# A change to a kernel

A Trainium2 kernel in raw Bass. Each change is traced through the code before it is run; then its result is given, and at the end why.

## The inputs

From the reference program:

~~~python
D_MODEL = 1024
BATCH = 1
SEQ = 256
DEPTH = 1
GRID_W = 64
CTX_LEN = 256
HG_HEADS = 4
HG_DK = 128
HG_DV = 128
GLA_HEADS = 4
GLA_DK = 64
GLA_DV = 128
GLA_GATE_RANK = 16
GLA_GATE_NORM = 16.0
HG_KW = HG_HEADS * HG_DK
HG_VW = HG_HEADS * HG_DV
GLA_KW = GLA_HEADS * GLA_DK
GLA_VW = GLA_HEADS * GLA_DV
D_MIX = HG_VW + GLA_VW
CHUNK = 64
PEER_HEADS = 8
PEER_NKEYS = 128
PEER_EXPERTS = PEER_NKEYS * PEER_NKEYS
PEER_DQ = 256
PEER_TOPK = 16
PEER_BLOCK = 128
ALPHA = (2.0 * DEPTH) ** 0.25
BETA = (8.0 * DEPTH) ** -0.25
EPS = 1e-6
LB_FLOOR = 1e-30
IN_SPLITS = (HG_KW, HG_KW, HG_KW, HG_VW, HG_VW, GLA_KW, GLA_KW, GLA_VW, GLA_VW, GLA_GATE_RANK, GLA_GATE_RANK)
D_IN = sum(IN_SPLITS)
IN_SPLIT_POINTS = [int(p) for p in np.cumsum(IN_SPLITS)[:-1]]
DEPTH_2 = 2
Q_BLOCK = 128
D_MIX_2 = D_MODEL
LRU_WIDTH = D_MIX_2 // 2
LRU_BLOCKS = 8
LRU_BLOCK_W = LRU_WIDTH // LRU_BLOCKS
CONV_W = 4
RG_C = 8.0
ATTN_WIDTH = D_MIX_2 - LRU_WIDTH
DIFF_HEADS = 4
DIFF_DH = DIFF_VDIM // 2
def setup_inputs(seed=0):
    out = dict(first_inputs(seed))
    for name, value in second_inputs(seed + 1).items():
        if name != "x":
            out[name + "_2"] = value
    return out
def setup_inputs(seed=0):
    import zlib
    import numpy as np
    out = dict(_drawn_inputs(seed))
    spreads = {}
    factors = {'ctx': 3.005,
     'c_ctx': 3.117,
     'b_ada': 3.127,
     'b_gk': 8.0,
     'hg_norm': 8.0,
     'gla_norm': 8.0,
     'ln1_g_2': 3.965,
     'ln2_g_2': 2.983,
     'gate_a_b_2': 8.0,
     'gate_x_b_2': 8.0,
     'lam_q1_2': 8.0,
     'lam_k1_2': 4.793,
     'lam_k2_2': 3.232,
     'subln_g_2': 8.0,
     'final_g_2': 2.889}
    for name, (base, spread) in spreads.items():
        noise = np.random.default_rng([zlib.crc32(name.encode()), seed]).standard_normal(out[name].shape)
        drawn = base * np.exp(spread * noise) if base else spread * noise
        out[name] = __import__('jax').numpy.asarray(drawn.astype(out[name].dtype))
    for name, factor in factors.items():
        out[name] = (out[name] * factor).astype(out[name].dtype)
    return out
~~~

## The kernel

This version passes the check below. Parts that the changes do not touch are left out, as marked.

~~~python
import math
from contextlib import ExitStack
import numpy as np
import concourse.bass as bass
from concourse import mybir
F32 = mybir.dt.float32
F32R = mybir.dt.float32r
I32 = mybir.dt.int32
U32 = mybir.dt.uint32
BF16 = mybir.dt.bfloat16
ALU = mybir.AluOpType
ACT = mybir.ActivationFunctionType
AX = mybir.AxisListType
P = 128
D = 1024
C = D // P
N = 256
# ... lines 18 to 40 left out
EXPERTS = 8
MORE = 3
WIDE = 2048
ROUNDS = EXPERTS + MORE
FAR = 1.0e6
DH = 64
# ... lines 47 to 54 left out
    at, out = 0, {}
# ... lines 56 to 63 left out
        self.sem = sem
        self.base = 0
    def at(self, k):
        return self.base + k
# ... lines 68 to 70 left out
    def __init__(self, eng, count, start=0):
        self.eng, self.count, self.k, self.start = eng, count, 0, start
# ... lines 73 to 82 left out
        self.bank = [ctx.enter_context(nc.psum_tensor(f"bank{i}", [P, 512], F32)) for i in range(8)]
# ... lines 84 to 88 left out
    def sb(self, ctx, name, shape, dt=F32):
        return ctx.enter_context(self.nc.sbuf_tensor(name, shape, dt))
    def count(self, name):
        if name not in self.counts:
            self.counts[name] = self.spare.pop() if self.spare else Count(self.ctx.enter_context(self.nc.semaphore(name)))
        return self.counts[name]
# ... lines 95 to 98 left out
        for count, k in reached:
# ... lines 100 to 145 left out
class Halver:
    def __init__(self, core, ctx, name, places=None):
        self.core = core
# ... lines 149 to 157 left out
        core, u = self.core, place % U
# ... lines 159 to 163 left out
        core, slot = self.core, self.core.slot[place % U]
# ... lines 165 to 169 left out
    def products(self, pe, place, i, out, high, low, opens=None, whole=True):
        core, nc = self.core, self.core.nc
        opens = opens if opens is not None else lambda c: c == 0
        pe.wait_ge(self.hi_ready.sem, self.hi_ready.at(place + 1) + i * 4)
        for c in range(C):
            nc.tensor.matmul(out(c), self.tile_hi[:, place % 2, c, :], high(c), start=opens(c), stop=False, skip_group_check=not whole)
            last = nc.tensor.matmul(out(c), self.tile_hi[:, place % 2, c, :], low(c), start=False, stop=False, skip_group_check=not whole)
        last.then_inc(self.hi_used.sem, 1)
        pe.wait_ge(self.lo_ready.sem, self.lo_ready.at(place + 3) + i * 4)
        for c in range(C):
            last = nc.tensor.matmul(out(c), self.tile_lo[:, place % 2, c, :], high(c), start=False,
                                    stop=(whole and c == C - 1), skip_group_check=not whole)
        last.then_inc(core.tiles_used.sem, 1)
# ... lines 183 to 261 left out
def norm_in(core, x, n, out, centre, groups, xc, sq, work):
# ... lines 263 to 266 left out
    mean, var, std, rstd = core.bank[4], core.bank[5], work[:, 0], work[:, 1]
# ... lines 268 to 319 left out
    shifted.passed(sum(C for g in groups if g[3] is not None))
def kernel_program(nc, a):
    with ExitStack() as ctx:
        core = Core(nc, ctx)
        vec = core.sb(ctx, "vec", [P, NVEC])
        const = core.sb(ctx, "const", [P, 4, P])
        core.avg = core.sb(ctx, "avg", [P, P])
        core.avg_head = core.sb(ctx, "avg_head", [P, P])
        core.zeros = core.sb(ctx, "zeros", [P, P])
        core.vcols = lambda name: vec[:, COLS[name][0]:COLS[name][0] + COLS[name][1]]
        core.col = lambda name, j: vec[:, COLS[name][0] + j:COLS[name][0] + j + 1]
        core.ident = const[:, 0, :]
        core.rot = const[:, 1, :]
        core.iota = const[:, 2, :]
        core.before = const[:, 3, :]
        core.x1 = core.sb(ctx, "x1", [P, C, N])
        core.mod = core.sb(ctx, "mod", [P, 48, 2])
        core.mod2 = core.sb(ctx, "mod2", [P, DEPTH_2 * 48, 1])
        core.c2s = core.sb(ctx, "c2s", [P, C, 1])
        core.gain = core.sb(ctx, "gain", [P, DEPTH_2, 2, C])
        core.rate = core.sb(ctx, "lru_rate", [P, DEPTH_2, 2, 4])
        first_mixer(core, a, vec, const)
        retrieval(core, a)
        core.h = core.sb(ctx, "h", [P, C, N])
# ... lines 344 to 352 left out
def front(core, ctx, a, vec, const):
# ... lines 354 to 360 left out
    def at(name, kb, shape, dt=F32):
        return nc.alloc_sbuf_tensor_at(name, shape, dt, offset=arena + int(kb * KB))
# ... lines 363 to 462 left out
    with nc.Block() as block:
# ... lines 464 to 516 left out
        def _(act):
# ... lines 518 to 590 left out
            def key_turned(k):
                i, d, half = k // 4, k // 2 % 2, k % 2
# ... lines 593 to 922 left out
        def _(pe):
# ... lines 924 to 991 left out
            def turn_keys(k):
                i, d, half = k // 4, k // 2 % 2, k % 2
# ... lines 994 to 1138 left out
        self.core, self.x, self.out, self.gain, self.shift = core, x, out, gain, shift
        self.mean, self.var = (b[:, 0:N] for b in banks)
        self.xc, self.sq = ctx_sb(f"{name}_centred", [P, C, N]), ctx_sb(f"{name}_squares", [P, C, N])
        self.std, self.rstd = (ctx_sb(f"{name}_{part}", [P, N]) for part in ("std", "rstd"))
# ... lines 1143 to 1145 left out
        ins = self.core.nc.tensor.matmul(self.mean, self.core.avg[:], self.x[:, c, :], start=(c == 0), stop=(c == C - 1))
# ... lines 1147 to 1150 left out
        ins = self.core.nc.tensor.matmul(self.var, self.core.avg[:], self.sq[:, c, :], start=(c == 0), stop=(c == C - 1))
# ... lines 1152 to 1173 left out
        for count, k in ((self.mean_ready, 1), (self.centred, C), (self.squared, C), (self.var_ready, 1), (self.std_ready, 1), (self.inverted, 1),
                         (self.scaled, C), (self.shifted, C)):
# ... lines 1176 to 1178 left out
    place = [32.0]
# ... lines 1180 to 1373 left out
    for count, k in ((loaded, 16), (late_loaded, 16 * (C - U)), (doubled, C), (used, SPLIT), (free, SPLIT), (added, C),
                     (lead_made, C + 1), (lead_scaled, U), (lead_summed, 2 * U), (lead_shifted, U), (rated, 2)):
# ... lines 1376 to 1393 left out
        sb = lambda name, shape, dt=F32: core.sb(ctx, name, shape, dt)
# ... lines 1395 to 1420 left out
def choose(core, a, split, qt, keys, picked, stage, early, within):
# ... lines 1422 to 1425 left out
    at, names = 0, {}
    sets = []
    for tt in range(2):
        at = next(places)
# ... lines 1430 to 1439 left out
        core.count(x) for x in ("keys_loaded", "keys_scored", "choose_vector_steps", "choice_exp", "choice_ready",
                                "choice_turned", "choice_kept", "scores_kept"))
# ... lines 1442 to 1450 left out
    with nc.Block() as block:
# ... lines 1452 to 1510 left out
        def _(dve):
# ... lines 1512 to 1518 left out
            def pick(tt, s, s_rest, v, vi, vif, cand, cand_rest, top, pos, rc, rcf, last_row, abf, hit, out, tot):
# ... lines 1520 to 1617 left out
    for count, k in ((scored, 8), (own, n_own.pop()), (scores_kept, 8), (expd, 2), (ready, 4), (turned, 2), (kept, 2), (used, TE), (geled, TE)):
# ... lines 1619 to 1739 left out
def experts(core, ctx, a, weights, split, side, early):
# ... lines 1741 to 1765 left out
    with nc.Block() as block:
# ... lines 1767 to 1810 left out
        def _(pe):
# ... lines 1812 to 1844 left out
            def round_(j, rows=(None, None)):
                for w in range(2):
                    if rows[w] is not None:
                        add_rows(rows[w])
                    pe.wait_ge(geled.sem, geled.at(w + 1) + j * 2)
                    dot(1 + 2 * w, j + B0, 1 - w)
                    pe.wait_ge(weighed.sem, weighed.at(E + w + 1) + j * 2)
                    add(2 + 2 * w, j + B0, w)
# ... lines 1853 to 1882 left out
        def _(act):
# ... lines 1884 to 1889 left out
            def round_(j):
                for w in range(2):
                    act.wait_ge(used.sem, used.at(E + 2 * w) + j * 4)
                    act.wait_ge(weighed.sem, weighed.at(E + w - 1) + j * 2)
                    gelu(w)
                    act_to_high(w, E + w, j * 2)
                    high(2 + 2 * w, j + B0)
                    high(3 + 2 * w, j + B0)
# ... lines 1898 to 1941 left out
        def _(dve):
# ... lines 1943 to 1951 left out
            def early_weigh(q, g=0):
                k, part = q // 4 % 2, q % 4
# ... lines 1954 to 1974 left out
            def round_(j, tiles=((), ()), g=0):
                for w in range(2):
                    dve.wait_ge(geled.sem, geled.at(w + 2) + j * 2)
                    weigh(w, E + w, act_g[:, w, :], j * 2 + (E + w), j * 2)
                    if tiles[w]:
                        add_tile(tiles[w][0], g)
                    dve.wait_ge(used.sem, used.at(E + 2 * w - 1) + j * 4)
                    act_to_low(w, E + w, j * 2)
                    lower(2 + 2 * w, j + B0)
                    if len(tiles[w]) == 2:
                        add_tile(tiles[w][1], g)
                    lower(3 + 2 * w, j + B0)
# ... lines 1987 to 2049 left out
        sb = lambda name, shape, dt=F32: core.sb(ctx, name, shape, dt)
# ... lines 2051 to 2075 left out
    def __init__(self, core, ctx, name, x, out, gain, shift, bank, room, halver=None, split=None, splits=0, rstd=None):
        self.core, self.x, self.out, self.gain, self.shift, self.var = core, x, out, gain, shift, bank[:, 0:N]
        self.halver, self.split, self.splits = halver, split, splits
        self.sq = room[:, 0:C, :]
        self.std = core.sb(ctx, f"{name}_std", [P, N])
        self.rstd = rstd if rstd is not None else core.sb(ctx, f"{name}_rstd", [P, N])
# ... lines 2082 to 2088 left out
        ins = self.core.nc.tensor.matmul(self.var, self.core.avg[:], self.sq[:, c, :], start=(c == 0), stop=(c == C - 1))
# ... lines 2090 to 2131 left out
        for count, k in ((self.squared, C), (self.var_ready, 1), (self.std_ready, 1), (self.inverted, 1), (self.scaled, C),
                         (self.shifted, C if self.split is None else 0)):
# ... lines 2134 to 2140 left out
        self.core = core
# ... lines 2142 to 2155 left out
        for count, k in ((self.made, C + 1), (self.rated, rated), (self.scaled, LEAD), (self.summed, summed)):
# ... lines 2157 to 2159 left out
        self.core, self.x, self.first, self.gate, self.products, self.lead, self.shift = core, x, first, gate, products, lead, shift
# ... lines 2161 to 2190 left out
class FromExperts:
    def __init__(self, core, x, first, room, rates, lead, shift, pos):
        self.core, self.x, self.first, self.lead, self.shift, self.pos = core, x, first, lead, shift, pos
# ... lines 2194 to 2201 left out
    def part(self, tt, half):
        return self.by_token[:, tt, 512 * half:512 * half + 512], self.core.bank[4 + 2 * tt + half][:, :]
    def tensor(self, pe, leading):
        core, nc = self.core, self.core.nc
        for half in range(2):
# ... lines 2207 to 2225 left out
        core, nc, x = self.core, self.core.nc, self.x
        for half in range(2):
# ... lines 2228 to 2283 left out
        core, nc = self.core, self.core.nc
# ... lines 2285 to 2291 left out
    def scalar(self, act):
        core, nc, x = self.core, self.core.nc, self.x
        for half in range(2):
# ... lines 2295 to 2307 left out
        for c in range(C):
            act.wait_ge(self.scaled.sem, self.scaled.at(c + 1))
            nc.scalar.activation(self.first.sq[:, c, :], x[:, c, :], ACT.Square, bias=self.beta[:, c:c + 1]).then_inc(self.first.squared.sem, 1)
    def passed(self):
        for count, k in ((self.kept_0, 2), (self.kept_1, 2), (self.turned, 4), (self.joined, C), (self.mean_ready, 1), (self.centred, C), (self.squared, C),
                         (self.var_ready, 1), (self.rooted, 1), (self.inverted, 1), (self.scaled, C), (self.moved, C), (self.gained, 5), (self.rated, 3),
                         (self.rate_steps, 3)):
# ... lines 2315 to 2318 left out
        self.core, self.a, self.cos, self.sin, self.hide, self.lam = core, a, cos, sin, hide, lam
        sb = lambda name, shape, dt=F32: core.sb(ctx, name, shape, dt)
# ... lines 2321 to 2376 left out
def mix_layer(core, ctx, a, l, x, mods, cos, sin, hide, lam, next_tiles, router, split, halver, after_rstd):
# ... lines 2378 to 2401 left out
    first = NormParts(core, ctx, f"before_{l}", x, h, core.gain[:, l, 0], mods(0), core.bank[5 if l == 0 else 3], z)
# ... lines 2403 to 2439 left out
    with nc.Block() as block:
# ... lines 2441 to 2463 left out
        def _(pe):
# ... lines 2465 to 2492 left out
            def tile(n):
# ... lines 2494 to 2503 left out
                elif w < 16:
                    for c in range(C):
                        if n == LEAD:
                            pe.wait_ge(first.shifted.sem, first.shifted.at(c + 1))
# ... lines 2508 to 2644 left out
        def _(act):
            def tile_high(k):
# ... lines 2647 to 2652 left out
                nc.scalar.activation(tile_hi(k), core.slot[u][:], ACT.Copy).then_inc(high_made.sem, 1)
            def next_high(n):
                u = n % U
                act.wait_ge(core.landed[u].sem, core.landed[u].at(16 * (T // U + 1 + n // U)))
                nc.scalar.activation(next_hi[n], core.slot[u][:], ACT.Copy).then_inc(halver.hi_ready.sem, 1)
            def activations_high(first_chunk, last_chunk):
                for c in range(first_chunk, last_chunk):
                    nc.scalar.activation(split.high[:, c, :], h[:, c, :], ACT.Copy).then_inc(halver.moving_split.sem, 1)
# ... lines 2661 to 2680 left out
            act.wait_ge(first.shifted.sem, first.shifted.at(C))
# ... lines 2682 to 2720 left out
            for g in range(H):
                act.wait_ge(flipped.sem, flipped.at(g + 1))
                nc.scalar.activation(pt[:, g], core.bank[g][:, :].rearrange("p (k n) -> p k n", n=N), ACT.Copy).then_inc(flip_kept.sem, 1)
# ... lines 2724 to 2732 left out
            if ahead:
# ... lines 2734 to 2738 left out
                nc.scalar.activation(g_high[:, :, N:N + 2], shift_twice, ACT.Copy).then_inc(gained_high.sem, 1)
                for n in range(U, AHEAD):
                    next_high(n)
                for c in range(C):
                    act.wait_ge(out_added.sem, out_added.at(c + 1))
                    nc.scalar.activation(g_high[:, c, 0:N], x[:, c, :], ACT.Copy, scale=second.gain[:, c:c + 1]).then_inc(gained_high.sem, 1)
# ... lines 2745 to 2916 left out
def feed_forward(core, ctx, gu, down, next_tiles, split, halver, rstd):
# ... lines 2918 to 2927 left out
    with nc.Block() as block:
# ... lines 2929 to 2941 left out
        def _(pe):
# ... lines 2943 to 2947 left out
            def down_part(i, u):
                pe.wait_ge(ready.sem, ready.at(u + 1) + i * U)
                if isinstance(i, int):
                    part = lambda t: t[:, i * U + u, :]
                else:
                    part = lambda t: t[:, bass.ds(i * U + u, 1), :].rearrange("p o n -> p (o n)")
# ... lines 2954 to 2965 left out
        def _(act):
# ... lines 2967 to 2969 left out
            def round_(place, i, before, here):
                for u in range(U):
                    halver.high(act, place + u, i)
                    if u == 1 and before is not None:
                        silu(1, before)
                    if u == 3 and here:
                        silu(0, i)
# ... lines 2977 to 2988 left out
        def _(dve):
# ... lines 2990 to 2998 left out
            def round_(place, i, before, here):
                for u in range(U):
                    halver.lower(dve, place + u, i)
                    if u == 1 and before is not None:
                        hidden(1, before)
                    if u == 3 and here:
                        hidden(0, i)
            def rescale():
# ... lines 3007 to 3010 left out
                for u, out in enumerate((turned_on[:], up[:])):
                    nc.vector.tensor_tensor(out, core.bank[4 + u][:, 0:N], rstd[:], ALU.mult).then_inc(rescaled.sem, 1)
# ... lines 3013 to 3039 left out
        core.landed[u].passed(16 * R)
def routed_feed_forward(core, ctx, a, x, gate):
# ... lines 3042 to 3048 stand in the diff
    by_expert = sb("logits_by_expert", [EXPERTS, N])
# ... lines 3050 to 3056 stand in the diff
    last_added, end_squared, end_var, end_rooted, end_inverted, end_scaled, stored = (core.count(x) for x in (
        "last_added", "end_squared", "end_variance", "end_rooted", "end_inverted", "end_scaled", "end_stored"))
    M = P
# ... lines 3060 to 3062 left out
    def load_gate_up(sp, u, w, t, half):
        sp.dma_start(wide[u][:].rearrange("p (t n) -> p t n", t=4), gu[w, bass.ds(t, 4), :, 512 * half:512 * half + 512].rearrange("t p n -> p t n"))            .then_inc(wide_landed[u].sem, 16)
    def load_down(sp, u, t):
        sp.dma_start(wide[u][:].rearrange("p (t n) -> p t n", t=2), down[bass.ds(t, 2)].rearrange("t p n -> p t n")).then_inc(wide_landed[u].sem, 16)
    def first_loads(sp):
        for u in range(U):
            load_gate_up(sp, u, u // 2, 0, u % 2)
# ... lines 3070 to 3081 stand in the diff
    hi_ready, lo_ready, used = core.count("wide_high_ready"), core.count("wide_low_ready"), core.count("wide_used")
    silued, hid_made, turned, hid_high, hid_ready = (core.count(n) for n in (
        "moe_silu", "moe_hidden", "moe_hidden_turned", "moe_hidden_high", "moe_hidden_low"))
# ... lines 3085 to 3094 stand in the diff
    def expert_of(eng, k):
        return eng.value_load(table[0:1, bass.ds(k, 1)], min_val=0, max_val=EXPERTS - 1)
    with nc.Block() as block:
        @block.sync
        def _(sp):
            def load(k, e, start):
                for n in range(start, T):
                    sp.wait_ge(lo_ready.sem, lo_ready.at(n - U + 1) + k * T)
                    if n < T1:
                        load_gate_up(sp, n % U, n % 4 // 2, e * FT + 4 * (n // 4), n % 2)
                    else:
                        load_down(sp, n % U, e * FT + 2 * (n - T1))
# ... lines 3107 to 3113 stand in the diff
                sp.dma_start(a["out"][:, 2 * part:2 * part + 2, :], core.h[:, 2 * part:2 * part + 2, :]).then_inc(stored.sem, 16)
            sp.wait_ge(stored.sem, stored.at(64))
        @block.tensor
        def _(pe):
            by_tile = lambda b: core.bank[b][:, :].rearrange("p (t m) -> p t m", t=4)
            def products(k, n, out, high, low, opens, closes):
                hi, lo = w_hi[n % NB], w_lo[n % NB]
                if n < T1:
                    part = lambda t, s: t[:, :, s * P:s * P + P]
                else:
                    part = lambda t, s: t[:, s, :].rearrange("p (t m) -> p t m", t=4)
                order = (0, 2, 1, 3) if n == T - 1 else (0, 1, 2, 3)
                pe.wait_ge(hi_ready.sem, hi_ready.at(n + 1) + k * T)
                for s in order:
                    nc.tensor.matmul(out(s), high(s), part(hi, s), start=s in opens, stop=False, skip_group_check=True)
                    nc.tensor.matmul(out(s), low(s), part(hi, s), start=False, stop=False, skip_group_check=True)
                pe.wait_ge(lo_ready.sem, lo_ready.at(n + 1) + k * T)
                for s in order:
                    last = nc.tensor.matmul(out(s), high(s), part(lo, s), start=False, stop=s in closes, skip_group_check=True)
                    if n == T - 1 and s == 2:
# ... lines 3134 to 3154 stand in the diff
                        nc.tensor.matmul(out, y_hi[:, m * P:m * P + P], back[:, :], start=True, stop=False)
                        last = nc.tensor.matmul(out, y_lo[:, m * P:m * P + P], back[:, :], start=False, stop=True)
                    last.then_inc(scattered.sem, 1)
            def turn(k, j):
                pe.wait_ge(hid_made.sem, hid_made.at(j + 1) + k * J)
                if j < 2 and not isinstance(k, int):
                    pe.wait_ge(added.sem, added.at(8) + k * C)
                elif j >= 2:
                    pe.wait_ge(hid_ready.sem, hid_ready.at(j - 1) + k * J)
# ... lines 3164 to 3177 stand in the diff
                    for j in range(4):
                        tt, c = q // 2, 4 * (q % 2) + j
                        last = nc.tensor.transpose(core.bank[4 + q][:, j * P:j * P + P], core.h[:, c, tt * P:tt * P + P], core.ident)
# ... lines 3181 to 3189 left out
            nc.tensor.matmul(core.bank[2][:, 0:EXPERTS], core.before, chosen[:, 0, :], start=True, stop=True)
            nc.tensor.matmul(core.bank[2][:, EXPERTS:2 * EXPERTS], ones[:], chosen[:, 0, :], start=True, stop=False)
            nc.tensor.matmul(core.bank[2][:, EXPERTS:2 * EXPERTS], core.before, chosen[:, 1, :], start=False, stop=True)\
                .then_inc(ranked.sem, 1)
# ... lines 3194 to 3218 stand in the diff
                    products(k, T1 + q, lambda s: by_tile(Y[s % 2]), lambda s: h_hi[:, 2 * q + s // 2, :], lambda s: h_lo[:, 2 * q + s // 2, :],
# ... lines 3220 to 3244 stand in the diff
                    if b == 0:
# ... lines 3246 to 3248 left out
                    nc.scalar.activation(y_hi[:, 512 * b:512 * b + 512], core.bank[Y[b]][:, :], ACT.Copy, scale=of_places[:, 0:1])\
                        .then_inc(y_kept.sem, 1)
            act.wait_ge(logits_made.sem, logits_made.at(1))
            nc.scalar.activation(by_expert[:], core.bank[3][0:EXPERTS, 0:N], ACT.Copy).then_inc(copied.sem, 1)
# ... lines 3253 to 3255 left out
            for q in range(4):
                act.wait_ge(flipped.sem, flipped.at(q + 1))
                nc.scalar.activation(ht[:, q // 2, 512 * (q % 2):512 * (q % 2) + 512], core.bank[4 + q][:, :], ACT.Copy).then_inc(flips.sem, 1)
            def high_tile(k, n):
# ... lines 3260 to 3289 stand in the diff
                nc.scalar.activation(sq[:, c, :], x[:, c, :], ACT.Square).then_inc(end_squared.sem, 1)
            nc.scalar.activation(warm[:], core.col("one", 0), ACT.Sqrt)
            act.wait_ge(end_var.sem, end_var.at(1))
# ... lines 3293 to 3303 stand in the diff
                steps.then(nc.vector.tensor_scalar(more[:], core.bank[1][:, 0:EXPERTS], float(P), None, ALU.is_gt))
                steps.then(nc.vector.tensor_tensor_scan(rank[:], more[:], more[:], 0.0, ALU.add, ALU.bypass))
                for j in range(MORE):
                    ins = nc.vector.scalar_tensor_tensor(which[:, j, :], rank[:], float(j + 1), more[:], ALU.is_equal, ALU.mult)
# ... lines 3308 to 3317 left out
                nc.vector.tensor_copy(table[0:1, :], tab[0:1, :]).then_inc(table_made.sem, 1)
                dve.wait_ge(table_made.sem, table_made.at(1))
            def take_shares(k):
                e = k if isinstance(k, int) else expert_of(dve, k)
                nc.vector.tensor_copy(of_tokens[:], shares[:, :, bass.ds(e, 1)]).then_inc(columns.sem, 1)
            def low_outputs(k, b):
# ... lines 3324 to 3334 stand in the diff
                                               ALU.mult, ALU.add).then_inc(added.sem, 1)
# ... lines 3336 to 3338 left out
            steps.then(nc.vector.memset(first[:], 0.0))
# ... lines 3340 to 3359 left out
            dve.wait_ge(ranked.sem, ranked.at(1))
# ... lines 3361 to 3367 stand in the diff
            steps.then(ins)
            steps.then(nc.vector.tensor_tensor(shares[:], weighted[:, :, 0, :], weighted[:, :, 1, :], ALU.add))
            tables(steps)
            def low_tile(k, n):
                dve.wait_ge(used.sem, used.at(n + 1) + k * T)
# ... lines 3373 to 3393 stand in the diff
                        dve.wait_ge(silued.sem, silued.at(j + 1) + k * J)
                        dve.wait_ge(used.sem, used.at(NB + 4 * j + 4) + k * T)
                        nc.vector.tensor_tensor(hid[:, j % 2, :], sg[:, j % 2, :], core.bank[UP[j % 2]][:, :], ALU.mult).then_inc(hid_made.sem, 1)
                    if n in (10, 14, 18, 22, 26, 28):
                        j = 5 if n == 28 else (n - 10) // 4
# ... lines 3399 to 3416 stand in the diff
            for m in range(C):
# ... lines 3418 to 3421 left out
            nc.vector.reciprocal(rstd[:], std[:]).then_inc(end_inverted.sem, 1)
# ... lines 3423 to 3451 left out
def lay_out(x, c, ctx, c_ctx, w_ada, b_ada, w_in, w_gk2, b_gk, hg_lower_bounds, hg_norm, gla_norm,
# ... lines 3453 to 3476 left out
    half = np.arange(P) % (DH // 2)
# ... lines 3478 to 3532 left out
~~~

## The check

Each version is built for the chip and then run in the instruction-level simulator with its race detector on. The run must end, and the outputs must be finite and agree with the reference within bounds. A version can fail by a data race, a semaphore race, a deadlock, NaN or inf, wrong values, a read of memory that it has not written, or a refusal by the build. The simulator fills memory that was never written with NaN and refuses most reads of bytes that still belong to an earlier tile.

## Change 1, to the kernel above

~~~diff
--- before.py
+++ after.py
@@ -3042,7 +3042,11 @@
     nc = core.nc
     sb = lambda name, shape, dt=F32: core.sb(ctx, name, shape, dt)
     shares, place_cols, first = sb("shares", [P, 2, EXPERTS]), sb("place_cols", [P, 2, EXPERTS]), sb("first", [P, ROUNDS + 1])
-    table, ht = sb("round_table", [1, ROUNDS + 2], I32), sb("h_tokens", [P, 2, D])
+    table = sb("round_table", [1, ROUNDS + 2], I32)
+    tokens_at = nc.sbuf_base
+    ht, ht_hi = sb("h_tokens", [P, 2, D]), sb("h_tokens_high", [P, 2, D], F32R)
+    ht_lo = nc.alloc_sbuf_tensor_at("h_tokens_low", [P, 2, D], F32R, offset=tokens_at)
+    sq = nc.alloc_sbuf_tensor_at("end_squares", [P, C, N], F32, offset=tokens_at)
     lg, top, idx, idf = sb("logits", [P, 2, EXPERTS]), sb("route_top", [P, 2, 8]), sb("route_idx", [P, 2, 8], U32), sb("route_idf", [P, 2, 8])
     e2, w2, warm = sb("route_e", [P, 2, 1]), sb("route_w", [P, 2, 2]), sb("route_warm", [P, 1])
     hot, weighted = sb("route_hot", [P, 2, 2, EXPERTS]), sb("route_weighted", [P, 2, 2, EXPERTS])
@@ -3050,7 +3054,7 @@
     chosen, more, rank = sb("route_chosen", [P, 2, EXPERTS]), sb("route_more", [P, EXPERTS]), sb("route_rank", [P, EXPERTS])
     which, named, tab = sb("route_which", [P, MORE, EXPERTS]), sb("route_named", [P, MORE, EXPERTS]), sb("route_tab", [P, ROUNDS + 2])
     ones = sb("route_ones", [P, P])
-    sq, std, rstd = sb("end_squares", [P, C, N]), sb("end_std", [P, N]), sb("end_rstd", [P, N])
+    std, rstd = sb("end_std", [P, N]), sb("end_rstd", [P, N])
     logits_made, copied, scored, own, picked_top, expd, chosen_made, ranked, totalled, flipped, flips, table_made = (core.count(x) for x in (
         "expert_logits", "expert_logits_kept", "routed", "route_vector_steps", "route_gap", "route_exp", "route_chosen_made",
         "route_ranked", "route_totalled", "tokens_turned", "tokens_copied", "round_table_made"))
@@ -3070,12 +3074,12 @@
     NB = 3
     w_hi = [sb(f"wide_high{i}", [P, 4, 512], F32R) for i in range(NB)]
     w_lo = [sb(f"wide_low{i}", [P, 4, 512], F32R) for i in range(NB)]
-    x_hi, x_lo = sb("xg_high", [P, C, M], F32R), sb("xg_low", [P, C, M], F32R)
+    x_hi, x_lo = sb("xg_high", [P, C, 2, M], F32R), sb("xg_low", [P, C, 2, M], F32R)
     sg = sb("silu_r", [P, 2, 512])
     hid = sb("hid_r", [P, 2, 512])
     h_hi, h_lo = sb("moe_hid_high", [P, FT, M], F32R), sb("moe_hid_low", [P, FT, M], F32R)
     y_hi, y_lo = sb("y_high", [P, D], F32R), sb("y_low", [P, D], F32R)
-    pick = sb("pick", [P, 2, M])
+    pick = sb("pick", [P, 2, 2, M], F32R)
     back = sb("back", [P, N], F32R)
     of_tokens = sb("shares_of_tokens", [P, 2, 1])
     of_places = sb("shares_of_places", [P, 1])
@@ -3085,10 +3089,19 @@
     picks, gathered, x_high, x_ready, backs, y_made, y_kept, y_split, scattered, added, columns, pick_turned = (core.count(n) for n in (
         "picks_ready", "tokens_gathered", "gathered_high", "gathered_low", "backs_ready", "outputs_made", "outputs_kept",
         "outputs_low", "outputs_scattered", "outputs_added", "share_columns", "picks_turned"))
+    tokens_high, tokens_low = core.count("tokens_high"), core.count("tokens_low")
+    PAIRED = (EXPERTS - 2) // 2
+    FIRST, EVEN, ODD, ALONE = range(4)
+    ALONE_FROM = 2 * PAIRED + 1
+    def opened(kind, i):
+        return 0 if kind == FIRST else i * 4 + 2 if kind == EVEN else i * 2 + (2 + 4 * PAIRED - 2 * ALONE_FROM)
+    place_of = lambda kind: 1 if kind == ODD else 0
     J = D_FF // 512
     T1, T2 = 4 * J, FT // 2
     T = T1 + T2
     G, UP, Y, TURN = (0, 1), (2, 3), (4, 5), (6, 7)
+    GATHERED = ((6, 7), (1, 3), (0, 2), (6, 7))
+    GATHERED_ALONE = ((0, 6), (2, 7))
     SPREAD = (1, 3, 6, 7)
     def n_rounds(eng):
         return eng.value_load(table[0:1, ROUNDS + 1:ROUNDS + 2], min_val=EXPERTS, max_val=ROUNDS)
@@ -3107,7 +3120,10 @@
             first_loads(sp)
             load(0, 0, U)
             sp.wait_ge(table_made.sem, table_made.at(1))
-            with sp.Fori(1, n_rounds(sp)) as k:
+            with sp.Fori(0, PAIRED) as i:
+                for r in range(1, 3):
+                    load(i * 2 + r, i * 2 + r, 0)
+            with sp.Fori(ALONE_FROM, n_rounds(sp)) as k:
                 load(k, expert_of(sp, k), 0)
             for part in range(4):
                 sp.wait_ge(end_scaled.sem, end_scaled.at(2 * part + 2))
@@ -3134,21 +3150,50 @@
                         last.then_inc(y_made.sem, 1)
                 last.then_inc(used.sem, 1)
                 return last
-            def gather(k):
-                pe.wait_ge(picks.sem, picks.at(1) + k)
+            def gather_first():
+                pe.wait_ge(picks.sem, picks.at(1))
                 for b in range(2):
                     for j in range(4):
                         for tt in range(2):
                             c = 4 * b + j
-                            last = nc.tensor.matmul(core.bank[6 + b][:, j * M:j * M + M], ht[:, tt, c * P:c * P + P], pick[:, tt, :],
+                            last = nc.tensor.matmul(core.bank[6 + b][:, j * M:j * M + M], ht[:, tt, c * P:c * P + P], pick[:, tt, 0, :].bitcast(F32),
                                                     start=(tt == 0), stop=(tt == 1))
                     last.then_inc(gathered.sem, 1)
-            def scatter(k):
+            def gather_two(i):
+                pe.wait_ge(picks.sem, picks.at(2) + i)
+                pe.wait_ge(hid_ready.sem, hid_ready.at(J) + i * (2 * J))
+                for g in range(4):
+                    if g == 3:
+                        pe.wait_ge(x_high.sem, x_high.at(1) + opened(EVEN, i))
+                        pe.wait_ge(x_ready.sem, x_ready.at(1) + opened(EVEN, i))
+                    for part, bank in ((ht_hi, GATHERED[g][0]), (ht_lo, GATHERED[g][1])):
+                        for j in range(2):
+                            c = 2 * g + j
+                            for tt in range(2):
+                                last = nc.tensor.matmul(core.bank[bank][:, 2 * M * j:2 * M * j + 2 * M], part[:, tt, c * P:c * P + P],
+                                                        pick[:, tt].rearrange("p r m -> p (r m)"), start=(tt == 0), stop=(tt == 1))
+                    last.then_inc(gathered.sem, 1)
+            def gather_alone(k):
+                pe.wait_ge(picks.sem, picks.at(2 + PAIRED - ALONE_FROM) + k)
+                pe.wait_ge(hid_ready.sem, hid_ready.at(0) + k * J)
+                for b in range(2):
+                    for part, bank in ((ht_hi, GATHERED_ALONE[b][0]), (ht_lo, GATHERED_ALONE[b][1])):
+                        for j in range(4):
+                            c = 4 * b + j
+                            for tt in range(2):
+                                last = nc.tensor.matmul(core.bank[bank][:, j * M:j * M + M], part[:, tt, c * P:c * P + P], pick[:, tt, 0, :],
+                                                        start=(tt == 0), stop=(tt == 1))
+                    last.then_inc(gathered.sem, 1)
+            def scatter(k, kind, i):
                 pe.wait_ge(backs.sem, backs.at(1) + k)
-                pe.wait_ge(x_ready.sem, x_ready.at(2) + k * 2)
                 for s in range(4):
                     if s % 2 == 0:
                         pe.wait_ge(y_split.sem, y_split.at(s // 2 + 1) + k * 2)
+                    if kind == EVEN:
+                        pe.wait_ge(x_high.sem, x_high.at((2, 2, 4, 4)[s]) + opened(kind, i))
+                        pe.wait_ge(x_ready.sem, x_ready.at((2, 2, 4, 4)[s]) + opened(kind, i))
+                    if kind == ALONE and s >= 2:
+                        pe.wait_ge(x_ready.sem, x_ready.at(s - 1) + opened(kind, k))
                     for j in range(2):
                         m = 2 * s + j
                         out = core.bank[SPREAD[s]][:, j * N:j * N + N]
@@ -3164,14 +3209,15 @@
                 for q in range(4):
                     last = nc.tensor.transpose(core.bank[TURN[j % 2]][:, q * P:q * P + P], hid[:, j % 2, q * P:q * P + P], core.ident)
                 last.then_inc(turned.sem, 1)
-            def turn_pick(k):
+            def turn_pick(k, place):
                 pe.wait_ge(columns.sem, columns.at(1) + k)
                 if not isinstance(k, int):
                     pe.wait_ge(y_split.sem, y_split.at(2) + k * 2)
                 for tt in range(2):
-                    nc.tensor.transpose(core.bank[4][:, tt * P:tt * P + P], pick[:, tt, :], core.ident)
+                    nc.tensor.transpose(core.bank[4][:, tt * P:tt * P + P], pick[:, tt, place, :].bitcast(F32), core.ident)
                 for tt in range(2):
-                    last = nc.tensor.matmul(core.bank[4][:, N:N + 1], pick[:, tt, :], of_tokens[:, tt, :], start=(tt == 0), stop=(tt == 1))
+                    last = nc.tensor.matmul(core.bank[4][:, N:N + 1], pick[:, tt, place, :].bitcast(F32), of_tokens[:, tt, :],
+                                            start=(tt == 0), stop=(tt == 1))
                 last.then_inc(pick_turned.sem, 1)
             def flip_tokens():
                 for q in range(4):
@@ -3194,25 +3240,36 @@
             nc.tensor.matmul(core.bank[1][:, 0:EXPERTS], ones[:], chosen[:, 0, :], start=True, stop=False)
             nc.tensor.matmul(core.bank[1][:, 0:EXPERTS], ones[:], chosen[:, 1, :], start=False, stop=True).then_inc(totalled.sem, 1)
             pe.wait_ge(flips.sem, flips.at(4))
-            gather(0)
-            def round_(k):
-                first_round = isinstance(k, int)
+            gather_first()
+            def round_(k, kind, i):
+                first_round = kind == FIRST
+                place = place_of(kind)
+                if kind == EVEN:
+                    gather_two(i)
+                if kind == ALONE:
+                    gather_alone(k)
+                if kind in (EVEN, ALONE):
+                    scatter(k, kind, i)
                 for j in range(J):
                     for w, banks in enumerate((G, UP)):
                         if j == 1 and not first_round:
                             pe.wait_ge(added.sem, added.at(2 + 2 * w) + k * C)
                         for half in range(2):
                             at = lambda s: 4 * half + s
-                            if j == 0 and w == 0:
-                                pe.wait_ge(x_ready.sem, x_ready.at(half + 1) + k * 2)
-                            products(k, 4 * j + 2 * w + half, lambda s: by_tile(banks[j % 2]), lambda s: x_hi[:, at(s), :], lambda s: x_lo[:, at(s), :],
-                                     (0,) if half == 0 else (), (3,) if half == 1 else ())
-                        if j == 0 and w == 0 and not first_round:
-                            scatter(k)
+                            if j == 0 and w == 0 and kind in (FIRST, ALONE):
+                                pe.wait_ge(x_high.sem, x_high.at(half + 1) + opened(kind, k))
+                                pe.wait_ge(x_ready.sem, x_ready.at(half + 1) + opened(kind, k))
+                            if j == 0 and w == 0 and kind == EVEN:
+                                pe.wait_ge(x_high.sem, x_high.at(2 * half + 2) + opened(kind, i))
+                                pe.wait_ge(x_ready.sem, x_ready.at(2 * half + 2) + opened(kind, i))
+                            products(k, 4 * j + 2 * w + half, lambda s: by_tile(banks[j % 2]), lambda s: x_hi[:, at(s), place, :],
+                                     lambda s: x_lo[:, at(s), place, :], (0,) if half == 0 else (), (3,) if half == 1 else ())
+                        if j == 0 and w == 0 and kind == ODD:
+                            scatter(k, kind, i)
                     if j > 0:
                         turn(k, j - 1)
                     else:
-                        turn_pick(k)
+                        turn_pick(k, place)
                 for q in range(T2):
                     if 2 * q % 4 == 0:
                         pe.wait_ge(hid_ready.sem, hid_ready.at(q // 2 + 1) + k * J)
@@ -3220,25 +3277,31 @@
                              (0, 1) if q == 0 else (), (2, 3) if q == T2 - 1 else ())
                     if q == 1:
                         turn(k, J - 1)
-                    if q == 5:
-                        pe.wait_ge(hid_ready.sem, hid_ready.at(J) + k * J)
-                        gather(k + 1)
             pe.sem_inc(scattered.sem, 4)
-            round_(0)
+            round_(0, FIRST, 0)
             pe.wait_ge(table_made.sem, table_made.at(1))
-            with pe.Fori(1, n_rounds(pe)) as k:
-                round_(k)
-            scatter(n_rounds(pe))
+            with pe.Fori(0, PAIRED) as i:
+                round_(i * 2 + 1, EVEN, i)
+                round_(i * 2 + 2, ODD, i)
+            with pe.Fori(ALONE_FROM, n_rounds(pe)) as k:
+                round_(k, ALONE, None)
+            scatter(n_rounds(pe), FIRST, None)
             for c in range(C):
                 pe.wait_ge(end_squared.sem, end_squared.at(c + 1))
                 last = nc.tensor.matmul(core.bank[0][:, 0:N], core.avg[:], sq[:, c, :], start=(c == 0), stop=(c == C - 1))
             last.then_inc(end_var.sem, 1)
         @block.scalar
         def _(act):
-            def copy_gathered(k):
+            def copy_gathered(kind, i):
                 for b in range(2):
-                    act.wait_ge(gathered.sem, gathered.at(b + 1) + k * 2)
-                    nc.scalar.activation(x_hi[:, 4 * b:4 * b + 4, :], core.bank[6 + b][:, :].rearrange("p (c m) -> p c m", m=M), ACT.Copy)\
+                    act.wait_ge(gathered.sem, gathered.at(b + 1) + opened(kind, i))
+                    bank = 6 + b if kind == FIRST else GATHERED_ALONE[b][0]
+                    nc.scalar.activation(x_hi[:, 4 * b:4 * b + 4, 0, :], core.bank[bank][:, :].rearrange("p (c m) -> p c m", m=M), ACT.Copy)\
+                        .then_inc(x_high.sem, 1)
+            def copy_two(i):
+                for g in range(4):
+                    act.wait_ge(gathered.sem, gathered.at(g + 1) + opened(EVEN, i))
+                    nc.scalar.activation(x_hi[:, 2 * g:2 * g + 2, :, :], core.bank[GATHERED[g][0]][:, :].rearrange("p (c r m) -> p c r m", c=2, r=2), ACT.Copy)\
                         .then_inc(x_high.sem, 1)
             def keep_outputs(k):
                 for b in range(2):
@@ -3260,30 +3323,37 @@
                 act.wait_ge(wide_landed[n % U].sem, wide_landed[n % U].at(16 * (n // U + 1)) + k * (16 * T // U))
                 act.wait_ge(used.sem, used.at(n + 1) + k * T)
                 nc.scalar.activation(w_hi[n % NB][:].rearrange("p c n -> p (c n)"), wide[n % U][:], ACT.Copy).then_inc(hi_ready.sem, 1)
-            def round_(k):
+            def round_(k, kind, i):
                 for n in range(T):
                     if n < T1 + 4 and n % 4 == 0 and n > 0:
                         j = n // 4 - 1
                         act.wait_ge(used.sem, used.at(NB + 4 * j + 2) + k * T)
                         nc.scalar.activation(sg[:, j % 2, :], core.bank[G[j % 2]][:, :], ACT.Silu).then_inc(silued.sem, 1)
-                    if n > 0 or not isinstance(k, int):
+                    if n > 0 or kind != FIRST:
                         high_tile(k, n)
+                    if n == C and kind == FIRST:
+                        nc.scalar.activation(ht_hi[:], ht[:], ACT.Copy).then_inc(tokens_high.sem, 1)
                     if n in (10, 14, 18, 22, 26, 28):
                         j = 5 if n == 28 else (n - 10) // 4
                         act.wait_ge(turned.sem, turned.at(j + 1) + k * J)
                         nc.scalar.activation(h_hi[:, 4 * j:4 * j + 4, :], core.bank[TURN[j % 2]][:, :].rearrange("p (t m) -> p t m", m=M), ACT.Copy)\
                             .then_inc(hid_high.sem, 1)
-                    if n == 1 and not isinstance(k, int):
+                    if n == 1 and kind != FIRST:
                         keep_outputs(k)
-                    if n == 32:
-                        copy_gathered(k + 1)
+                        if kind == EVEN:
+                            copy_two(i)
+                        if kind == ALONE:
+                            copy_gathered(kind, k)
             act.sem_inc(y_kept.sem, 2)
             high_tile(0, 0)
-            copy_gathered(0)
-            round_(0)
+            copy_gathered(FIRST, 0)
+            round_(0, FIRST, 0)
             act.wait_ge(table_made.sem, table_made.at(1))
-            with act.Fori(1, n_rounds(act)) as k:
-                round_(k)
+            with act.Fori(0, PAIRED) as i:
+                round_(i * 2 + 1, EVEN, i)
+                round_(i * 2 + 2, ODD, i)
+            with act.Fori(ALONE_FROM, n_rounds(act)) as k:
+                round_(k, ALONE, None)
             keep_outputs(n_rounds(act))
             for c in range(C):
                 act.wait_ge(last_added.sem, last_added.at(c + 1))
@@ -3293,11 +3363,12 @@
             nc.scalar.activation(std[:], core.bank[0][:, 0:N], ACT.Sqrt, bias=core.col("eps", 0)).then_inc(end_rooted.sem, 1)
         @block.vector
         def _(dve):
-            def make_pick(k):
-                e = k if isinstance(k, int) else expert_of(dve, k)
-                for tt in range(2):
-                    ins = nc.vector.tensor_scalar(pick[:, tt, :], core.iota, first[:, bass.ds(k, 1)], place_cols[:, tt, bass.ds(e, 1)],
-                                                  ALU.add, ALU.is_equal)
+            def make_picks(k, n=1):
+                for r in range(n):
+                    e = k + r if isinstance(k, int) else expert_of(dve, k + r)
+                    for tt in range(2):
+                        ins = nc.vector.tensor_scalar(pick[:, tt, r, :], core.iota, first[:, bass.ds(k + r, 1)], place_cols[:, tt, bass.ds(e, 1)],
+                                                      ALU.add, ALU.is_equal)
                 ins.then_inc(picks.sem, 1)
             def tables(steps):
                 dve.wait_ge(totalled.sem, totalled.at(1))
@@ -3324,11 +3395,21 @@
                 dve.wait_ge(y_kept.sem, y_kept.at(b + 1) + k * 2)
                 nc.vector.scalar_tensor_tensor(y_lo[:, 512 * b:512 * b + 512], core.bank[Y[b]][:, :], of_places[:, 0:1],
                                                y_hi[:, 512 * b:512 * b + 512].bitcast(F32), ALU.mult, ALU.subtract).then_inc(y_split.sem, 1)
-            def low_gathered(k):
+            def low_gathered_first():
                 for b in range(2):
-                    dve.wait_ge(x_high.sem, x_high.at(b + 1) + k * 2)
-                    nc.vector.tensor_tensor(x_lo[:, 4 * b:4 * b + 4, :], core.bank[6 + b][:, :].rearrange("p (c m) -> p c m", m=M),
-                                            x_hi[:, 4 * b:4 * b + 4, :].bitcast(F32), ALU.subtract).then_inc(x_ready.sem, 1)
+                    dve.wait_ge(x_high.sem, x_high.at(b + 1))
+                    nc.vector.tensor_tensor(x_lo[:, 4 * b:4 * b + 4, 0, :], core.bank[6 + b][:, :].rearrange("p (c m) -> p c m", m=M),
+                                            x_hi[:, 4 * b:4 * b + 4, 0, :].bitcast(F32), ALU.subtract).then_inc(x_ready.sem, 1)
+            def low_gathered_alone(k):
+                for b in range(2):
+                    dve.wait_ge(gathered.sem, gathered.at(b + 1) + opened(ALONE, k))
+                    nc.vector.tensor_copy(x_lo[:, 4 * b:4 * b + 4, 0, :], core.bank[GATHERED_ALONE[b][1]][:, :].rearrange("p (c m) -> p c m", m=M))\
+                        .then_inc(x_ready.sem, 1)
+            def low_two(i):
+                for g in range(4):
+                    dve.wait_ge(gathered.sem, gathered.at(g + 1) + opened(EVEN, i))
+                    nc.vector.tensor_copy(x_lo[:, 2 * g:2 * g + 2, :, :], core.bank[GATHERED[g][1]][:, :].rearrange("p (c r m) -> p c r m", c=2, r=2))\
+                        .then_inc(x_ready.sem, 1)
             def take(k, m):
                 dve.wait_ge(scattered.sem, scattered.at(m // 2 + 1) + k * 4)
                 nc.vector.scalar_tensor_tensor(x[:, m, :], core.bank[SPREAD[m // 2]][:, m % 2 * N:m % 2 * N + N], gate[:, m:m + 1], x[:, m, :],
@@ -3361,7 +3442,7 @@
             steps.then(nc.vector.scalar_tensor_tensor(place_cols[:], core.bank[2][:, 0:2 * EXPERTS].rearrange("p (t e) -> p t e", t=2), 1.0,
                                                       chosen[:], ALU.add, ALU.mult))
             steps.then(nc.vector.tensor_scalar(place_cols[:], place_cols[:], 1.0, None, ALU.subtract))
-            make_pick(0)
+            make_picks(0)
             for tt in range(2):
                 for k in range(2):
                     ins = nc.vector.tensor_scalar(weighted[:, tt, k, :], hot[:, tt, k, :], w2[:, tt, k:k + 1], None, ALU.mult)
@@ -3373,21 +3454,29 @@
                 dve.wait_ge(hi_ready.sem, hi_ready.at(n + 1) + k * T)
                 nc.vector.tensor_tensor(w_lo[n % NB][:].rearrange("p c n -> p (c n)"), wide[n % U][:],
                                         w_hi[n % NB][:].rearrange("p c n -> p (c n)").bitcast(F32), ALU.subtract).then_inc(lo_ready.sem, 1)
-            def round_(k):
+            def round_(k, kind, i):
                 for n in range(T):
-                    if n > 0 or not isinstance(k, int):
+                    if n > 0 or kind != FIRST:
                         low_tile(k, n)
-                    if n == 1 and not isinstance(k, int):
+                    if n == C + 1 and kind == FIRST:
+                        dve.wait_ge(tokens_high.sem, tokens_high.at(1))
+                        nc.vector.tensor_tensor(ht_lo[:], ht[:], ht_hi[:].bitcast(F32), ALU.subtract).then_inc(tokens_low.sem, 1)
+                    if n == 1 and kind != FIRST:
                         for b in range(2):
                             low_outputs(k, b)
-                    if 3 <= n < 7 and not isinstance(k, int):
+                        if kind == EVEN:
+                            low_two(i)
+                        if kind == ALONE:
+                            low_gathered_alone(k)
+                    if 3 <= n < 7 and kind != FIRST:
                         for m in range(2 * n - 6, 2 * n - 4):
                             take(k, m)
                     if n == C:
                         dve.wait_ge(pick_turned.sem, pick_turned.at(1) + k)
                         nc.vector.tensor_copy(of_places[:], core.bank[4][:, N:N + 1])
                         nc.vector.tensor_copy(back[:, :], core.bank[4][:, 0:N]).then_inc(backs.sem, 1)
-                        make_pick(k + 1)
+                        if kind != EVEN:
+                            make_picks(k + 1, 1 if kind == ALONE else 2)
                         take_shares(k + 1)
                     if n >= 5 and n % 4 == 1 and n < T1 + 4:
                         j = n // 4 - 1
@@ -3399,18 +3488,19 @@
                         dve.wait_ge(hid_high.sem, hid_high.at(j + 1) + k * J)
                         nc.vector.tensor_tensor(h_lo[:, 4 * j:4 * j + 4, :], core.bank[TURN[j % 2]][:, :].rearrange("p (t m) -> p t m", m=M),
                                                 h_hi[:, 4 * j:4 * j + 4, :].bitcast(F32), ALU.subtract).then_inc(hid_ready.sem, 1)
-                    if n == 32:
-                        low_gathered(k + 1)
             dve.sem_inc(y_split.sem, 2)
             dve.sem_inc(y_made.sem, 1)
             dve.sem_inc(backs.sem, 1)
             dve.sem_inc(added.sem, 8)
             low_tile(0, 0)
             take_shares(0)
-            low_gathered(0)
-            round_(0)
-            with dve.Fori(1, n_rounds(dve)) as k:
-                round_(k)
+            low_gathered_first()
+            round_(0, FIRST, 0)
+            with dve.Fori(0, PAIRED) as i:
+                round_(i * 2 + 1, EVEN, i)
+                round_(i * 2 + 2, ODD, i)
+            with dve.Fori(ALONE_FROM, n_rounds(dve)) as k:
+                round_(k, ALONE, None)
             rounds = n_rounds(dve)
             for b in range(2):
                 low_outputs(rounds, b)
~~~

### Trace

1. Hunks in order.
 - Allocation: `ht_hi` (8 KiB) is new; `ht_lo` and `sq` are laid at `tokens_at`, the start of `ht`. `x_hi`/`x_lo` gain a two-wide place dimension, and `pick` becomes `[P, 2, 2, M]` F32R.
 - Constants: `PAIRED`=3, `ALONE_FROM`=7, `opened`, bank tables, two new counts.
 - SP: rounds 1..6 in a loop of pairs, the rest alone.
 - PE: `gather_first`, `gather_two`, `gather_alone`; `scatter` and `round_` take a kind, `turn_pick` takes a place; the gather at q == 5 goes.
 - ACT: `copy_two`, token high split at n == 8, and the copy at n == 32 moves to n == 1.
 - DVE: `make_picks`, `low_two`, `low_gathered_alone`, token low split at n == 9.

2. Sizes. `n in (10, …, 28)` with j up to 5 gives J=6, so T1=24, FT=24, T2=12, T=36. Both 36/4 and 36/3 are whole, so `n % U` and `n % NB` stay continuous across rounds.
 Rounds: 0 FIRST; i=0,1,2 give (1,2),(3,4),(5,6); ALONE runs 7 to n_rounds-1, and n_rounds is at least 8. Every round is covered once.
 Space: `sq` gives back 8 KiB; `ht_hi` +8, `x` +8, `pick` +1, net +9 KiB. The total cannot be formed, since the core's slots and NVEC are left out.

3. `gathered`, `x_high`, `x_ready`: FIRST adds 2, each EVEN 4, each ALONE 2. EVEN i opens at 2+4i: 2, 6, 10. After i=2 the value is 14; ALONE k=7 opens at 14 + 2 + 12 - 14 = 14, and k=8 at 16. The copies add the same numbers on ACT and DVE. The counts match.

4. `picks`: `make_picks(0)` gives 1, FIRST n==8 gives 2, and each ODD gives 3, 4, 5. `gather_two(i)` waits for 2+i. `gather_alone(7)` waits for 2+3-7+7=5, and k=8 waits for 6, made in ALONE round 7. The last ODD, k=6, makes picks for 7 and 8; index 8 lies inside `first` (12) and `table` (13). Place 0 for 8 is made again by ALONE 7. No trip starves.

5. Can picks be overwritten while read? DVE waits `pick_turned.at(1) + k` before writing. PE raises it in `turn_pick` after the gather of that round; ODD's comes after both places were turned, and EVEN makes none. Closed by `if kind != EVEN`.

6. Does anything wait on `tokens_low`? No printed line does. PE first reads `ht_hi`/`ht_lo` in `gather_two(0)`, after `hid_ready.at(J)`, that is 6. DVE raises the sixth at n==28 of FIRST, while the split is issued at n==9 on that same queue, after `dve.wait_ge(tokens_high.sem, tokens_high.at(1))`. The Trainium skill's tensor engine page calls the vector queue strict FIFO, so the later increment stands behind the split; ACT's write is carried through `tokens_high`. The unused count hurts nothing.

7. The overlay of `ht_lo` on `ht`: DVE subtracts in place. Readers of `ht` are `gather_first`, finished before `low_gathered_first` passes (`gathered` → `x_high`), and ACT's high copy, covered by `tokens_high`. The two-port hazard on overlap is for single-source ops; this is `tensor_tensor`, which the vector engine page says has no such mode. ACT reads its own `ht` after waiting on `gathered`, itself after `flips.at(4)`. `sq` (8·256·4 = 8 KiB, same size) is written after `last_added`; the lines raising that are left out, but the printed final takes wait on `scattered`, raised by PE after its last gather.

8. Banks at `gather_two`. `hid_ready` ≥ 6+12i means all of rounds 0..2i: (2i+1)·6. The sixth follows turn 5, which follows `hid_made` 6, which follows the last `silued`. So G, UP and TURN banks 0..3, 6, 7 have been read. Earlier scatter reads ended at n=6 of that DVE round.
 g3 reuses (6,7) after `x_high` 1 and `x_ready` 1: ACT has read 6, DVE 7. Scatter then writes bank 1 (ACT's g1 read, `x_high` 2), bank 3 (DVE's g1, `x_ready` 2), then 6 and 7 at count 4. Products open bank 0, then bank 2, after count 4, which includes g2's (0,2). Every reuse has its wait.

9. ALONE: banks (0,6),(2,7). Scatter banks 1 and 3 are free; s=2 waits `x_ready` 1 for bank 6, s=3 waits 2 for bank 7. Bank 0's products wait `x_high` 1; bank 2's come after half 1's `x_high` 2. ODD lost the old `x_ready.at(2)+k*2` wait in scatter. Its banks 6 and 7 are covered instead by the preceding round's products at q=10, `hid_ready.at(q // 2 + 1)` = 6.

10. Deadlock in an EVEN round? PE's g0..g2 need only the previous round. ACT at n==1 does `high_tile`, `keep_outputs`, `copy_two`; `used.at(2)+k*T`, with the NB offset shown by `used.at(NB+4*j+2)`, asks only for previous tiles. DVE at n==1 does `low_outputs`, then `low_two`, needing `y_kept` and `gathered`. g3 needs group 1 from both, then they take group 4. Scatter needs `backs`, `y_split` and those, and nothing of tile 2. All advance. ODD does tiles 0 and 1, then scatter, which n==1 feeds. In FIRST, ACT's n==8 split precedes `high_tile` 9, so DVE's wait at n==9 is met.

11. Writes to `x_hi`/`x_lo`: both engines wait `gathered`, raised after PE's prior products, so no old reader remains. EVEN fills both places; ODD reads place 1. `low_gathered_first` fills place 0 only, and FIRST reads place 0.

12. Operand rules. `gather_two` has F32R on both sides and 2·M=256 columns; two groups fill 512 fp32, one bank. Groups open and close one after another, so no `first_mm` disturbs an open sum. `gather_first` and `turn_pick` bitcast `pick` to F32 beside F32 operands. 0/1 picks select high and low exactly, so x_hi + x_lo keeps the earlier precision.

13. SP: `load(i*2+r, i*2+r, 0)` assumes table entry k is k for k<8. The table's fill is left out; FIRST's literal expert 0 and `MORE` extra rounds agree with it, and DVE's `e = k + r` uses the same rule for 1 and 2. `lo_ready` and landing offsets keep k·T.

14. No fault was found. The riskiest new access is PE's read of `ht_lo` over `ht`, closed by `hid_ready.at(J)`; after it come the bank reuses, closed by the `opened` waits. What stays open is 9 KiB more SBUF and the unseen allocator. The forecast is a pass.

Verdict before the run: it passes the check (chance of passing: 81 in 100).

### Result

The version was refused by the build.

~~~text
AssertionError: SBUF tensor h_tokens_low_16061 offset=59796 not aligned to 32
  line 3619, in kernel: kernel_program(nc, a)
  line 344, in kernel_program: second_block(core, a)
  line 2072, in second_block: routed_feed_forward(core, c1, a, x, m(5))
  line 3048, in routed_feed_forward: ht_lo = nc.alloc_sbuf_tensor_at("h_tokens_low", [P, 2, D], F32R, offset=tokens_at)
~~~

## Trying a fix

The message refuses `h_tokens_low` because its offset, 59796, is not a multiple of 32: 59796 = 32 · 1868 + 20. The offset comes from `tokens_at = nc.sbuf_base`, read just after `round_table`, whose row is `ROUNDS + 2` = 13 int32 words, 52 bytes. 59796 - 52 = 59744 is a multiple of 32, so the base is the raw end of that tensor, and the allocator likely rounds up only when `ht` is placed, to 59808. The overlay then also misses the start of `ht`. `sq` uses the same number and would be refused next. A repair has to supply the true start of `ht`. Reading the base after `ht` and subtracting its 2 · D · 4 = 8192 bytes gives it whatever the padding; rounding the old base by hand would presume the allocator's rule.

~~~diff
--- before.py
+++ after.py
@@ -3044,6 +3044,7 @@
     shares, place_cols, first = sb("shares", [P, 2, EXPERTS]), sb("place_cols", [P, 2, EXPERTS]), sb("first", [P, ROUNDS + 1])
     table = sb("round_table", [1, ROUNDS + 2], I32)
-    tokens_at = nc.sbuf_base
-    ht, ht_hi = sb("h_tokens", [P, 2, D]), sb("h_tokens_high", [P, 2, D], F32R)
+    ht = sb("h_tokens", [P, 2, D])
+    tokens_at = nc.sbuf_base - 2 * D * 4
+    ht_hi = sb("h_tokens_high", [P, 2, D], F32R)
     ht_lo = nc.alloc_sbuf_tensor_at("h_tokens_low", [P, 2, D], F32R, offset=tokens_at)
     sq = nc.alloc_sbuf_tensor_at("end_squares", [P, C, N], F32, offset=tokens_at)
~~~

Both overlays now start where `ht` starts and cover exactly its 8192 bytes, so neither `ht_lo` nor `sq` touches `ht_hi`. The patch adds no bytes and changes no count. The risk is that the base does not end exactly at `ht`, or that `ht` itself is unaligned; the 52-byte arithmetic speaks against both. The refusal came before any loop was built, so the SBUF total, register use and new waits are still untested. A pass is more likely than not. Chance of passing: 76 in 100.

The patched version passed the check.

The build accepts both explicit offsets and the check passes; the patched version was not run on a chip. The patch cures the fault for the check and gives up nothing. The run does not print where `ht` starts, and "whatever the padding" goes too far: padding counted behind `ht` would shift the result. Rounding up the base read before `ht` was another place to mend, under the rounding the try guessed. The refusal came before the loops of `routed_feed_forward` were built, but whether it came before any loop cannot be read here: `kernel_program` had already called `first_mixer` and `retrieval`, whose code is largely left out.

## Why change 1 failed

The rule comes from the message: an SBUF tensor placed at a given offset must start on a multiple of 32. Before the change no line of this function's printed allocations gave an offset. `ht` and `sq` each came from `sb`, so the allocator chose both addresses, and neither had to coincide with another tensor.

On a chip. The build refuses this version, so no program exists and nothing reaches a chip.

The trace in hindsight. Step 1 called `tokens_at` "the start of `ht`" and step 7 built the in-place subtraction on that. Neither asked what number `nc.sbuf_base` holds between two allocations. Step 2 counted only how much space grows, not where the new addresses fall, and step 12 checked dtypes, columns and bitcasts but not the two explicit offsets.

The size of `table` could be worked out from `ROUNDS = EXPERTS + MORE`, and the very next line reads the base. A tensor whose row is not a multiple of 32 bytes directly before such a read was reason enough to doubt the offset.

Step 7 also spoke of "the printed final takes". Of that loop only `for m in range(C):` is printed, and its body is left out, so that part of the step rests on unseen lines.

Step 14 named the read of `ht_lo` over `ht` as the riskiest access but closed it with a semaphore, `hid_ready.at(J)`, which says nothing about address.

The other numbers recount correctly: 9 KiB net growth, the `opened` values 2, 6, 10 and 14, and the pick counts up to 6. The patched version passed with them unchanged.

To carry over. When a change lays a tensor at an offset read from the allocator's current base, add up the bytes per partition of the tensors just before it, check the result against the 32-byte alignment of explicit offsets, and check that the tensor to be overlaid really starts there.
